# A change to a kernel

A Trainium2 kernel in raw Bass. Each change is traced through the code before it is run; then its result is given, and at the end why.

## The inputs

From the reference program:

~~~python
D_MODEL = 1024
BATCH = 1
SEQ = 256
DEPTH = 2
CTX_LEN = 256
GRID_W = 64
EPS = 1e-6
ROPE_BASE = 10000.0
Q_BLOCK = 128
MLA_HEADS = 8
MLA_Q_RANK = 384
MLA_KV_RANK = 256
MLA_NOPE = 64
MLA_ROPE = 32
MLA_V = 64
MLA_SCALE = (MLA_NOPE + MLA_ROPE) ** -0.5
GLA_HEADS = 4
GLA_DK = 64
GLA_DV = 128
GLA_GATE_RANK = 16
GLA_GATE_TAU = 16.0
GLA_CHUNK = 64
GLA_QK_W = GLA_HEADS * GLA_DK
GLA_V_W = GLA_HEADS * GLA_DV
NA_HEADS = 8
NA_HEAD_DIM = 64
NA_KH = 8
NA_KW = 16
NA_W = NA_HEADS * NA_HEAD_DIM
NA_SCALE = NA_HEAD_DIM ** -0.5
FFN_HIDDEN = ((8 * D_MODEL + 3 * 256 - 1) // (3 * 256)) * 256
N_BRANCH = 3
MLA_OUT_W = MLA_HEADS * MLA_V
A_SPLITS = (MLA_Q_RANK, MLA_KV_RANK, MLA_ROPE)
B_SPLITS = (GLA_QK_W, GLA_QK_W, GLA_V_W, GLA_V_W, GLA_GATE_RANK, GLA_GATE_RANK)
C_SPLITS = (NA_W, NA_W, NA_W)
GROUP_SPLITS = (sum(A_SPLITS), sum(B_SPLITS), sum(C_SPLITS), N_BRANCH * D_MODEL)
IN_WIDTH = sum(GROUP_SPLITS)
_first_inputs = first_inputs
HEAD_DIM = 64
WINDOW = 128
def setup_inputs(seed=0):
    out = dict(first_inputs(seed))
    for name, value in second_inputs(seed + 1).items():
        if name != "x":
            out[name + "_2"] = value
    return out
def setup_inputs(seed=0):
    import zlib
    import numpy as np
    out = dict(_drawn_inputs(seed))
    spreads = {}
    factors = {'diff_subln_g_2': 8.0, 'swa_sink_2': 8.0}
    for name, (base, spread) in spreads.items():
        noise = np.random.default_rng([zlib.crc32(name.encode()), seed]).standard_normal(out[name].shape)
        drawn = base * np.exp(spread * noise) if base else spread * noise
        out[name] = __import__('jax').numpy.asarray(drawn.astype(out[name].dtype))
    for name, factor in factors.items():
        out[name] = (out[name] * factor).astype(out[name].dtype)
    return out
~~~

## The kernel

This version passes the check below. Parts that the changes do not touch are left out, as marked.

~~~python
import math
from contextlib import ExitStack, contextmanager
import numpy as np
import concourse.bass as bass
from concourse import mybir
F32, F32R, BF16, I32 = mybir.dt.float32, mybir.dt.float32r, mybir.dt.bfloat16, mybir.dt.int32
ALU, ACT, AX = mybir.AluOpType, mybir.ActivationFunctionType, mybir.AxisListType
P = 128
D, KD = 1024, 8
S, T = 256, 512
L = 2
QR, KVR, NOPE, ROPE, HD = 384, 256, 64, 32, 64
# ... lines 13 to 82 left out
    def tick(self, label=None, by=1):
        self.count += by
        if label is not None:
            self.marks[label] = (self.count, 0, 1)
        return self.sem, by
    def mark(self, label):
        self.marks[label] = (self.count, 0, 1)
    def at(self, label, turn=None):
        if self.known is None:
            return self.sem, 1
        base, per, n = self.known[label]
        if turn is None:
            return self.sem, base + per * (n - 1)
        return self.sem, turn * per + base if per else base
def program(nc, a, out, known):
    signals = {}
    with ExitStack() as stack:
# ... lines 100 to 116 left out
        pe_done, act_done = signal("pe_done"), signal("act_done")
        dve_done, pool_done = signal("dve_done"), signal("pool_done")
# ... lines 119 to 131 left out
        def at(offset, name, shape, dt=F32):
            n = int(np.prod(shape[1:])) * (2 if dt == BF16 else 4)
            t = nc.alloc_sbuf_tensor_at(name, shape, dt, offset=offset)
            return t, offset + ((n + 31) // 32) * 32
# ... lines 136 to 148 left out
        eps = sb("eps", [P, 3])
# ... lines 150 to 159 left out
        modt, _ = at(y_at, "modt", [P, 48 * P])
        gates, _ = at(y_at - 3 * T * 4, "gates", [P, 3, T])
# ... lines 162 to 166 left out
        psum = stack.enter_context(nc.psum_tensor("psum", [P, 8, 512], F32))
        bank = [psum[:, b, :] for b in range(8)]
# ... lines 169 to 184 left out
        ytok, _ = at(y_at + 4 * T * 4, "ytok", [P, 4, 512])
        downs, _ = at(o_att, "downs", [P, 5, T])
        rt, _ = at(y_at + 8 * T * 4, "rt", [P, S])
        st8, _ = at(y_at + 9 * T * 4, "st8", [P, 16])
# ... lines 189 to 194 left out
        ktok, _ = at(y_at + 8 * T * 4, "ktok", [P, 4, S])
# ... lines 196 to 198 left out
        expc, _ = at(y_at + 10 * T * 4, "expc", [P, 2, T])
        o_t = o
        lr, _ = at(o_t, "lr", [P, T])
        gtmp, o = at(o_t + 2048, "gtmp", [P, 512])
        attm, o = at(o, "attm", [P, 512])
        state, _ = at(y_at - 2 * T * 4, "state", [P, 2, 2, S])
# ... lines 205 to 209 left out
        nk, o = at(o, "nk", [P, 4, T])
# ... lines 211 to 213 left out
        nst, o = at(o, "nst", [P, 16])
# ... lines 215 to 221 left out
        yl, _ = at(y_at, "yl", [P, 12, T], F32R)
        h_n, _ = at(scratch, "h_n", [P, 3, T])
# ... lines 224 to 231 left out
        subln, o = at(o, "subln", [P, L, P])
# ... lines 233 to 240 left out
        apt, o = at(o, "apt", [P, 2, S])
        ast, o = at(o, "ast", [P, 24])
        ytok2, _ = at(y_at + 14 * S * 4, "ytok2", [P, 2, D])
        ed, o = at(o, "ed", [P, 2, T])
        top = max(top, o)
        f2, _ = at(y_at, "f2", [P, 14, S])
# ... lines 247 to 252 stand in the diff
            name, l_ = tag
            return 24 * l_ + 8 * ("ffn1", "out2", "ffn2").index(name)
# ... lines 255 to 284 left out
        def line(*panels):
            first = len(sizes)
            segments.append((1, first, list(panels)))
            sizes.extend(s for s, _ in panels)
            return first
        def loop(turns, *panels):
            first = len(sizes)
            segments.append((turns, first, list(panels)))
            sizes.extend(s for _ in range(turns) for s, _ in panels)
# ... lines 294 to 343 left out
        def split_act(act, p0, per=0, it=0, turns=1):
# ... lines 345 to 351 left out
            act.activation(whi[slot][:, 0:size], raw[slot][:, 0:size], ACT.Copy).then_inc(hi_ready, 1)
# ... lines 353 to 390 left out
        def act_squares(act, tag, srcs, cols, eps_i, n_feat, bk, ready):
# ... lines 392 to 397 left out
            act.activation(stat[:, cols], bank[bk][:, cols], ACT.Sqrt, bias=eps[:, eps_i:eps_i + 1],
                           scale=1.0 / n_feat).then_inc(*act_done.tick((tag, "std")))
        def dve_rstd(dve, tag, cols):
            dve.wait_ge(*act_done.at((tag, "std")))
            dve.reciprocal(stat[:, cols], stat[:, cols]).then_inc(*dve_done.tick((tag, "rstd")))
            dve.wait_ge(*dve_done.at((tag, "rstd")))
# ... lines 404 to 412 left out
        def _(pe):
# ... lines 414 to 453 left out
            def generic_t(l_tag, p, toks, g0, banks=(4, 5, 6, 7)):
# ... lines 455 to 463 left out
                    else:
                        m.then_inc(*pe_done.tick((l_tag, "mm", g)))
# ... lines 466 to 496 stand in the diff
                for i, t in enumerate(toks):
                    for b in range(n_tiles // 4):
# ... lines 499 to 505 left out
            def ffn(tag, p0, t0, cols, last=False, fresh=None):
                if fresh is not None:
                    pe.wait_ge(*dve_done.at((fresh, "rstd")))
# ... lines 509 to 548 left out
            for l in range(L):
# ... lines 550 to 616 left out
                raw_items = mla_items(l)
# ... lines 618 to 632 left out
                items = [dict(nk=nk, dv=64, scores=mla_scores(hd, q, k0, nk), p=lambda j: pr[:, j % 2, :],
                              pt=lambda j: prt[:, j % 2, :],
# ... lines 635 to 753 left out
                na_list = sorted(raw_items, key=lambda x: (x[1], x[0]))
                items = [dict(nk=n_, dv=64, scores=na_scores(hd, q, k0, n_), p=lambda j: npr[:, j % 2, :],
                              pt=lambda j: nprt[:, j % 2, :],
# ... lines 757 to 823 left out
            for l in range(L):
                for which in (1, 2):
                    if which == 2:
# ... lines 827 to 864 left out
                        def diff_scores(hd, q):
                            def run(b, b2):
                                for c in range(2):
                                    m = pe.matmul((b, b2)[c][:, 0:S], f2[64 * c:64 * c + 64, hd, P * q:P * q + P],
# ... lines 869 to 876 left out
                        items = [dict(nk=S, dv=P, diff=True, scores=diff_scores(hd, q), p=lambda j: ap_[:, j % 2, :],
                                      pt=lambda j: apt[:, j % 2, :], v=[dvt[:, c, P * hd:P * hd + P] for c in range(2)])
                                 for hd in range(4) for q in range(2)]
                        items += [dict(nk=S, dv=64, scores=swa_scores(hd, q), p=lambda j: ap_[:, j % 2, :],
                                       pt=lambda j: apt[:, j % 2, :],
                                       v=[dvt[:, c, 512 + 64 * (hd // 4):576 + 64 * (hd // 4)] for c in range(2)])
                                  for hd in range(8) for q in range(2)]
                        attend(tg, items, lambda n: None)
# ... lines 885 to 887 left out
                        stage(pe, "pe", tg, ("att2", l))
# ... lines 889 to 916 left out
        def _(act):
# ... lines 918 to 923 left out
            for v in range(2):
                m = act.activation(ch[:, :, v], sq[:, 0, 8 * v:8 * v + 8], ACT.Copy)
# ... lines 926 to 929 left out
            def norm_hi(tag, nk, src, dst, parts, rdy):
                for k in range(nk):
                    act.wait_ge(*dve_done.at((tag, "t", k)))
                    for cols, bias in parts(k):
                        if bias is None:
                            m = act.activation(dst(k, cols), src(k, cols), ACT.Copy)
                        else:
                            m = act.activation(dst(k, cols), src(k, cols), ACT.Identity, bias=bias)
# ... lines 938 to 944 stand in the diff
                        act.wait_ge(*dve_done.at((tag, "max", n)))
                        if it_.get("diff"):
# ... lines 947 to 969 stand in the diff
                    step(p, per, it, turns)
                    act.wait_ge(panel_used, it * per + (p + 1))
# ... lines 972 to 975 left out
                    act.activation(hidh[:, s_, c, :], hidf[:, c, :], ACT.Copy).then_inc(hid_hi, 1)
# ... lines 977 to 990 left out
            for l in range(L):
# ... lines 992 to 1012 left out
                for name, n_, c_, off, bk, dst in (("q", 3, slice(0, TM), 0, 6, qdh), ("kv", 2, slice(0, T), 3, 5, kvh)):
                    t2 = (tg, name)
                    act.wait_ge(*dve_done.at((tg, "ev", 5)))
                    for k in range(n_):
# ... lines 1017 to 1019 left out
                    act.wait_ge(*pe_done.at((t2, "sum", n_ - 1)))
                    act.activation(stat[:, c_], bank[bk][:, c_], ACT.Sqrt, bias=eps[:, 0:1],
                                   scale=1.0 / (P * n_)).then_inc(*act_done.tick((t2, "std")))
                    for k in range(n_):
                        act.wait_ge(*dve_done.at((t2, "t", k)))
                        act.activation(dst[:, k, c_], downs[:, off + k, c_], ACT.Copy).then_inc(*act_done.tick((t2, "hi", k)))
                raw_items = mla_items(l)
                per = len(raw_items) // HEADS
                def q_evac(hd):
# ... lines 1029 to 1032 left out
                    act.activation(qt[0:QH, hd % 2, 0:TM], bank[6][0:QH, 0:TM], ACT.Copy, scale=MLA_SCALE
# ... lines 1034 to 1036 left out
                def hook(n):
                    if n % per == 1 and n // per + 1 < HEADS:
                        q_evac(n // per + 1)
# ... lines 1040 to 1046 stand in the diff
                tg = ("gla", l)
                p0 = base["gla", l]
                stage(act, "act", tg, ("mla", l))
                for j in range(5):
                    step(p0 + j)
                for t in range(4):
                    act.wait_ge(*dve_done.at((tg, "negabs", t)))
                    act.activation(expc[:, 0, :], gtmp[:], ACT.Exp).then_inc(*act_done.tick((tg, "zexp", t)))
                    act.wait_ge(*act_done.at((tg, "zexp", t)))
                    act.activation(expc[:, 1, :], expc[:, 0, :], ACT.Ln, bias=1.0).then_inc(*act_done.tick((tg, "ln", t)))
                    act.wait_ge(*dve_done.at((tg, "la", t)))
                for d, dn in enumerate("fb"):
# ... lines 1059 to 1062 left out
                    for f in range(2):
                        act.wait_ge(*pe_done.at((dt_, "cum", f)))
                        act.activation(expc[:, f, :], bank[4 + f], ACT.Exp).then_inc(*act_done.tick((dt_, "expp", f)))
                        act.activation(kinv[:, f, :], bank[4 + f], ACT.Exp, scale=-1.0).then_inc(*act_done.tick((dt_, "expn", f)))
                    for t in range(4):
                        act.wait_ge(*pe_done.at((dt_, "rem", t)))
                        act.activation(kend[:, t, :], bank[6 + t % 2][:, 0:S], ACT.Exp).then_inc(*act_done.tick((dt_, "rem", t)))
# ... lines 1070 to 1077 left out
                for i in range(OT):
                    if i:
                        act.wait_ge(*act_done.at((tg, "ss", i - 1, 3)))
                    for hd in range(4):
                        act.activation(expc[:, 0, P * hd:P * hd + P], bank[i][:, P * hd:P * hd + P], ACT.Square,
                                       accum_out=gst[:, 4 * i + hd:4 * i + hd + 1]).then_inc(*act_done.tick((tg, "ss", i, hd)))
                act.wait_ge(*act_done.at((tg, "ss", OT - 1, 3)))
                act.activation(gst[:, 0:4 * OT], gst[:, 0:4 * OT], ACT.Sqrt, bias=eps[:, 0:1], scale=1.0 / P
# ... lines 1086 to 1094 left out
                na_list = sorted(raw_items, key=lambda x: (x[1], x[0]))
                def turned(i):
                    act.wait_ge(*pe_done.at((tg, "turn", i)))
                    act.activation(y[:, 8:12, P * i:P * i + P], bank[6].rearrange("p (c n) -> p c n", c=4), ACT.Copy
                                   ).then_inc(*act_done.tick((tg, "turned", i)))
                def na_hook(n):
# ... lines 1101 to 1107 stand in the diff
                tg = ("merge", l)
                p0 = base["merge", l]
                stage(act, "act", tg, ("na", l))
                for k in range(12):
                    m = act.activation(yh[:, k, 0:TM], y[:, k, 0:TM], ACT.Copy)
# ... lines 1113 to 1130 left out
                for k in range(8):
                    act.activation(xh[:, k, 0:TM], mf[:, k, 0:TM], ACT.Copy).then_inc(*act_done.tick((tg, "mh", k)))
# ... lines 1133 to 1153 left out
            act.activation(ast[:, 0:2 * L], ast[:, 0:2 * L], ACT.Exp).then_inc(*act_done.tick("lam exp"))
            act_squares(act, "final", [h[:, k, 0:S] for k in range(8)], slice(0, S), 0, D, 6, lambda k: None)
            for k in range(8):
                act.wait_ge(*dve_done.at(("final", "t", k)))
                act.activation(xh[:, k, 0:S], h[:, k, 0:S], ACT.Copy).then_inc(*act_done.tick(("final", "hi", k)))
            end("act", "block2")
            prev = "block2"
            def layer_norm_act(tg):
                act.wait_ge(*pe_done.at((tg, "mean", 7)))
                act.activation(rtmp[:, 0, :], bank[ln_bank(tg)][:, 0:S], ACT.Copy, scale=1.0 / D
# ... lines 1164 to 1166 left out
                for k in range(8):
                    act.wait_ge(*dve_done.at((tg, "t", k)))
                    act.activation(xh[:, k, 0:S], h[:, k, 0:S], ACT.Identity, bias=col("ln_b_2", ln_col(tg) + k)
                                   ).then_inc(*act_done.tick((tg, "hi", k)))
            for l in range(L):
                for which in (1, 2):
                    if which == 2:
# ... lines 1174 to 1176 left out
                            step(base[tg] + j)
                        end("act", tg)
# ... lines 1179 to 1189 stand in the diff
                        for i in range(2):
                            for hd in range(4):
# ... lines 1192 to 1200 stand in the diff
                                g = 2 * i + b
                                act.wait_ge(*pe_done.at(((tg, "y"), "turn", g)))
                                act.activation(xh[:, 4 * b:4 * b + 4, P * i:P * i + P], bank[6 + g % 2].rearrange("p (c n) -> p c n", c=4),
                                               ACT.Copy).then_inc(*act_done.tick((tg, "turned hi", g)))
                        end("act", tg)
                        tg = ("out2", l)
                        stage(act, "act", tg, ("att2", l))
# ... lines 1208 to 1223 left out
        def _(dve):
# ... lines 1225 to 1243 left out
            def modulated_norm(tg, l, tile0, cols_n):
                w = "norm1_w" if tile0 == 0 else "norm2_w"
                for v in range(2):
                    m = dve.scalar_tensor_tensor(mul[:, v, :], mod[:, 2 * l + v, tile0 + 8:tile0 + 16], 1.0,
                                                 par[:, PAR[w][0] + 8 * l:PAR[w][0] + 8 * l + 8], ALU.add, ALU.mult)
# ... lines 1249 to 1251 left out
                for k in range(9):
                    if k < 8:
                        if k >= 3:
                            dve.wait_ge(*dve_done.at((tg, "lo", k - 3)))
                        for kind, c in KINDS[:cols_n // S]:
                            m = dve.scalar_tensor_tensor(h_n[:, k % 3, c], h[:, k, c], mul[:, kind, k:k + 1], stat[:, c],
                                                         ALU.mult, ALU.mult)
                        m.then_inc(*dve_done.tick((tg, "t", k)))
                    if k:
                        j = k - 1
                        dve.wait_ge(*act_done.at((tg, "hi", j)))
                        for kind, c in KINDS[:cols_n // S]:
# ... lines 1264 to 1286 stand in the diff
                            dve.wait_ge(*dve_done.at((tag, "m0", n)))
                            dve.tensor_scalar(it_["st"](n, 0), it_["st"](n, 0), it_["sink"], -1.0, ALU.max, ALU.mult
                                              ).then_inc(*dve_done.tick((tag, "max", n)))
                        else:
                            dve.tensor_reduce(it_["st"](n, 0), b[:, 0:it_["nk"]], AX.X, ALU.max, negate=True
                                              ).then_inc(*dve_done.tick((tag, "max", n)))
                    if 1 <= n <= N and items[n - 1].get("diff"):
                        j = n - 1
                        it_ = items[j]
                        dve.wait_ge(*act_done.at((tag, "exp", j)))
                        dve.reciprocal(it_["st2"](j, 2), it_["st2"](j, 2)).then_inc(*dve_done.tick((tag, "r", j)))
# ... lines 1298 to 1300 left out
                        dve.tensor_tensor(it_["st"](j, 3), it_["st"](j, 3), it_["neglam"], ALU.mult)
                        dve.tensor_scalar(it_["p"](j), it_["e"](j)[:, 0:S], it_["st"](j, 2), None, ALU.mult
                                          ).then_inc(*dve_done.tick((tag, "a0", j)))
# ... lines 1304 to 1316 stand in the diff
                            dve.wait_ge(*act_done.at((tag, "sink", j)))
                            dve.tensor_tensor(it_["st"](j, 2), it_["st"](j, 2), it_["st"](j, 3), ALU.add
                                              ).then_inc(*dve_done.tick((tag, "den", j)))
                            dve.wait_ge(*dve_done.at((tag, "den", j)))
# ... lines 1321 to 1327 stand in the diff
                    step(p, per, it, turns)
                    dve.wait_ge(silu_done, it * nstep + (t + 1))
                    if t >= 2:
                        dve.wait_ge(hid_hi, it * nstep + (t - 1))
                    dve.tensor_tensor(hidf[:, c, :], sg[:, c, :], bank[4 + c][:, S:2 * S], ALU.mult).then_inc(hid_done, 1)
# ... lines 1333 to 1354 left out
            for l in range(L):
# ... lines 1356 to 1403 left out
                def rope(dst, rot, label):
                    dve.tensor_tensor(rt[R, :], rot, sin1, ALU.mult)
                    dve.tensor_tensor(dst, dst, cos1, ALU.mult).then_inc(*dve_done.tick((label, "c")))
# ... lines 1407 to 1410 left out
                for name, n_, c_, off, hi_, lo_, w in (("q", 3, slice(0, TM), 0, qdh, qdl, "mla_q_norm_w"),
# ... lines 1412 to 1414 left out
                    for k in range(n_):
                        dve.scalar_tensor_tensor(downs[:, off + k, c_], downs[:, off + k, c_], col(w, n_ * l + k), stat[:, c_],
                                                 ALU.mult, ALU.mult).then_inc(*dve_done.tick((t2, "t", k)))
                    for k in range(n_):
# ... lines 1419 to 1425 left out
                raw_items = mla_items(l)
                per = len(raw_items) // HEADS
# ... lines 1428 to 1437 left out
                def hook(n):
                    if n % per == 1 and n // per + 1 < HEADS:
                        heads(n // per + 1)
# ... lines 1441 to 1447 stand in the diff
                    dve_done.mark(((tg, "y"), "ready", i))
                turn_evac((tg, "y"), range(OT), lambda i, b, src: dve.tensor_copy(y[:, 0:4, P * i:P * i + P], src))
# ... lines 1450 to 1454 left out
                for j in range(5):
                    step(p0 + j)
                    n = (2, 2, 4, 4, 1)[j]
                    for i in range(n):
                        product(dve, tg, p0 + j, i, n, g)
                        b = bank[4 + g % 4]
                        if j == 0:
                            m = dve.tensor_scalar(gq[:, i, :], b, 64 ** -0.5, None, ALU.mult)
# ... lines 1463 to 1470 left out
                for t in range(4):
# ... lines 1472 to 1475 left out
                    dve.scalar_tensor_tensor(gtmp[:], la[:, t, :], 2.0, zb, ALU.mult, ALU.subtract).then_inc(*dve_done.tick((tg, "negabs", t)))
# ... lines 1477 to 1480 left out
                for d, dn in enumerate("fb"):
# ... lines 1482 to 1486 left out
                    for f in range(2):
                        dve.wait_ge(*act_done.at((dt_, "expp", f)))
                        dve.tensor_tensor(qdec[:, f, :], gq[:, f, :], expc[:, f, :], ALU.mult)
                        dve.wait_ge(*act_done.at((dt_, "expn", f)))
                        m = dve.tensor_tensor(kinv[:, f, :], gk[:, f, :], kinv[:, f, :], ALU.mult)
                    m.then_inc(*dve_done.tick((dt_, "kinv")))
                    for t in range(4):
                        dve.wait_ge(*act_done.at((dt_, "rem", t)))
                        dve.tensor_tensor(kend[:, t, :], kend[:, t, :], ktok[:, t, :], ALU.mult).then_inc(*dve_done.tick((dt_, "kend", t)))
# ... lines 1496 to 1506 left out
                    for n, chunk in enumerate(order):
# ... lines 1508 to 1513 left out
                        for f in range(2):
                            for b in range(2):
                                q = slice(64 * b, 64 * b + 64)
                                m = dve.scalar_tensor_tensor(state[q, (n + 1) % 2, f, P * b:P * b + P], state[q, n % 2, f, P * b:P * b + P],
                                                             expc[q, f, c_:c_ + 1], bank[4 + n % 2][q, P * f:P * f + P], ALU.mult, ALU.add)
# ... lines 1519 to 1522 left out
                dve.reciprocal(gst[:, 0:4 * OT], gst[:, 0:4 * OT]).then_inc(*dve_done.tick((tg, "grstd")))
                dve.wait_ge(*dve_done.at((tg, "grstd")))
                for i in range(OT):
                    for hd in range(4):
                        m = dve.scalar_tensor_tensor(gv[:, i, P * hd:P * hd + P], bank[i][:, P * hd:P * hd + P],
                                                     gst[:, 4 * i + hd:4 * i + hd + 1], gln[:, l, :], ALU.mult, ALU.mult)
# ... lines 1529 to 1531 left out
                    dve.tensor_tensor(gv[:, i, :], gv[:, i, :], la[:, i, :], ALU.mult).then_inc(*dve_done.tick(((tg, "y"), "ready", i)))
# ... lines 1533 to 1540 left out
                for j in range(6):
                    step(p0 + j)
                    n = 2 if j < 4 else 4
                    for i in range(n):
                        product(dve, tg, p0 + j, i, n, g)
                        b = bank[4 + g % 4]
                        if j < 2:
                            m = dve.tensor_scalar(nq[:, 2 * j + i, 0:TM], b[:, 0:TM], HD ** -0.5, None, ALU.mult)
# ... lines 1549 to 1553 left out
                        g += 1
                na_list = sorted(raw_items, key=lambda x: (x[1], x[0]))
# ... lines 1556 to 1562 stand in the diff
                def pre_y(j):
                    if j % HEADS == 0 and j:
                        dve.wait_ge(*pe_done.at((tg, "turn", j // HEADS - 1)))
                attend(tg, items, pre_y=pre_y)
# ... lines 1567 to 1575 left out
                with repeat(dve, 8) as it:
# ... lines 1577 to 1580 left out
                    dve.tensor_tensor(mt[:, 0, c], gates[:, 0, c], bank[3][:, c], ALU.mult)
                    dve.tensor_tensor(mt[:, 1, c], gates[:, 1, c], bank[4][:, c], ALU.mult).then_inc(*dve_done.tick((tg, "ab")))
                    step(p0 + 2, 3, it, 8)
                    dve.wait_ge(panel_used, it * 3 + (p0 + 3))
                    dve.tensor_tensor(mt[:, 2, c], gates[:, 2, c], bank[5][:, c], ALU.mult)
# ... lines 1586 to 1596 left out
                for j in range(4):
                    step(base[tg] + j)
                    for i in range(2):
                        g = 2 * j + i
                        product(dve, tg, base[tg] + j, i, 2, g)
                        for kind, cc in KINDS[:TM // S]:
                            m = dve.scalar_tensor_tensor(h[:, g, cc], bank[4 + g % 4][:, cc], mod[:, 2 * l + kind, 16 + g:17 + g],
                                                         h[:, g, cc], ALU.mult, ALU.add)
# ... lines 1605 to 1610 left out
                for part in range(TM // S):
# ... lines 1612 to 1616 left out
                    for k in range(8):
                        cc = KINDS[part][1]
                        dve.scalar_tensor_tensor(h[:, k, cc], bank[k // 2][:, S * (k % 2):S * (k % 2) + S],
                                                 mod[:, 2 * l + part, 40 + k:41 + k], h[:, k, cc], ALU.mult, ALU.add
# ... lines 1621 to 1627 left out
            dve.tensor_scalar(ang[:, 2, :], ang[:, 2, :], const2("inv"), None, ALU.mult).then_inc(*dve_done.tick("ang"))
# ... lines 1629 to 1635 left out
            for n in range(2):
                dve.tensor_scalar(rtmp[:, 1, :], ang[:, 2, :], 1.0 / TWO_PI, 0.25 * n, ALU.mult, ALU.add).then_inc(*dve_done.tick(("u", n)))
# ... lines 1638 to 1641 left out
                for i, c_ in enumerate((P1, P2, P3)):
                    dve.scalar_tensor_tensor(ang[:, n, :], rtmp[:, 1, :], -c_, src, ALU.mult, ALU.add).then_inc(*dve_done.tick(("less", n, i)))
# ... lines 1644 to 1650 left out
            for l in range(L):
                for c_ in range(2):
                    dve.tensor_tensor(ltmp(l, c_), lamv[:, l, 2 * c_, :], lamv[:, l, 2 * c_ + 1, :], ALU.mult
                                      ).then_inc(*dve_done.tick(("lam", l, c_)))
                    dve.wait_ge(*dve_done.at(("lam", l, c_)))
                    dve.tensor_reduce(ast[:, 2 * l + c_:2 * l + c_ + 1], ltmp(l, c_), AX.X, ALU.add
                                      ).then_inc(*dve_done.tick("lam dots" if (l, c_) == (L - 1, 1) else None))
            dve.wait_ge(*act_done.at("lam exp"))
            for l in range(L):
                lambda_init = 0.8 - 0.6 * math.exp(-0.3 * l)
                dve.scalar_tensor_tensor(lam[:, l:l + 1], ast[:, 2 * l + 1:2 * l + 2], -lambda_init, ast[:, 2 * l:2 * l + 1],
                                         ALU.add, ALU.subtract)
                dve.tensor_scalar(subln[:, l, :], subln[:, l, :], 1.0 - lambda_init, None, ALU.mult).then_inc(*dve_done.tick(("lam", l)))
            dve_rstd(dve, "final", slice(0, S))
            for k in range(9):
                if k < 8:
                    dve.scalar_tensor_tensor(h[:, k, 0:S], h[:, k, 0:S], col("final_norm_w", k), stat[:, 0:S], ALU.mult, ALU.mult
# ... lines 1668 to 1674 left out
            def layer_norm_dve(tg):
# ... lines 1676 to 1679 left out
                for k in range(9):
                    if k < 8:
                        dve.scalar_tensor_tensor(h[:, k, 0:S], h[:, k, 0:S], col("ln_g_2", ln_col(tg) + k), stat[:, 0:S], ALU.mult, ALU.mult
# ... lines 1683 to 1688 left out
            for l in range(L):
                for which in (1, 2):
                    if which == 2:
# ... lines 1692 to 1695 left out
                        for j in range(9):
                            step(p0 + j)
                            n = 3 if j == 8 else 2
                            for i in range(n):
# ... lines 1700 to 1711 left out
                                dve.tensor_scalar(dst, src, sc, None, ALU.mult).then_inc(*dve_done.tick((tg, "ev", g)))
                                g += 1
                        for i in range(13):
                            dve.wait_ge(*pe_done.at((tg, "rot", i)))
                            dve.tensor_tensor(rtmp[:, i % 2, :], bank[i % 2][:, 0:S], sin2[:], ALU.mult)
                            dve.tensor_tensor(f2[:, i, :], f2[:, i, :], cos2[:], ALU.mult).then_inc(*dve_done.tick((tg, "cos", i)))
# ... lines 1718 to 1720 left out
                        dve.tensor_copy(f2[:, 13, :], bank[2][:, 0:S]).then_inc(*dve_done.tick((tg, "swap")))
                        end("dve", tg)
# ... lines 1723 to 1731 stand in the diff
                                 for hd in range(4) for q in range(2)]
                        items += [dict(nk=S, dv=64, st=st, sink=sink[:, l, hd:hd + 1], bias=cst2[:, o_ + S * q:o_ + S * q + S],
                                       bias_cols=(0, S), y=ytok2[:, q, 512 + 64 * hd:576 + 64 * hd])
# ... lines 1735 to 1746 stand in the diff
                            dst = slice(4 * b, 4 * b + 4)
                            return dve.tensor_tensor(xl[:, dst, P * i:P * i + P], src, xh[:, dst, P * i:P * i + P].bitcast(F32), ALU.subtract)
# ... lines 1749 to 1751 left out
                        stage(dve, "dve", tg, ("att2", l))
                        dve_done.mark((tg, "ml"))
                        dve.wait_ge(*pool_done.at((("ffn1", l), "h", 7)))
                        for j in range(4):
                            step(base[tg] + j)
                            for i in range(2):
                                g = 2 * j + i
                                product(dve, tg, base[tg] + j, i, 2, g)
                                dve.scalar_tensor_tensor(h[:, g, 0:S], h[:, g, 0:S], ALPHA, bank[4 + g % 4][:, 0:S], ALU.mult, ALU.add
# ... lines 1761 to 1773 left out
                    for k in range(8):
                        dve.scalar_tensor_tensor(h[:, k, 0:S], h[:, k, 0:S], 2 * ALPHA, bank[k // 2][:, S * (k % 2):S * (k % 2) + S],
                                                 ALU.mult, ALU.add).then_inc(*dve_done.tick((tg, "u", k)))
# ... lines 1777 to 1785 left out
        def _(pool):
# ... lines 1787 to 1789 left out
            pool.memset(eps[:, 0:1], EPS1)
            pool.memset(eps[:, 1:2], EPS2)
            pool.memset(eps[:, 2:3], 4 * EPS2)
# ... lines 1793 to 1815 left out
            for l in range(L):
# ... lines 1817 to 1855 left out
                pool.wait_ge(*bias_loaded.at(("bias", l)))
                pool.wait_ge(lo_ready_pool, p0 + 2)
                for r in range(2):
# ... lines 1859 to 1862 left out
                    pool.affine_select(b[:, :, 16:64], b[:, :, 16:64], pattern=[[0, 48], [-1, 48]], compare_op=ALU.is_ge, fill=NEG,
                                       base=-9, channel_multiplier=1).then_inc(*pool_done.tick((tg, "bias", r)))
                    pool.wait_ge(*pool_done.at((tg, "bias", r)))
# ... lines 1866 to 1903 left out
        def _(sp):
# ... lines 1905 to 1989 left out
def kernel(**inputs):
# ... lines 1991 to 2000 left out
    _, known = build(None)
    nc, _ = build(known)
    return run_bass_kernel_spmd(nc, [arrays], core_ids=[0]).results[0]["out"]
~~~

## The check

Each version is built for the chip and then run in the instruction-level simulator with its race detector on. The run must end, and the outputs must be finite and agree with the reference within bounds. A version can fail by a data race, a semaphore race, a deadlock, NaN or inf, wrong values, a read of memory that it has not written, or a refusal by the build. The simulator fills memory that was never written with NaN and refuses most reads of bytes that still belong to an earlier tile.

## Change 1, to the kernel above

~~~diff
--- before.py
+++ after.py
@@ -247,6 +247,12 @@
         assert top <= nc.sbuf_usable_end, (top, nc.sbuf_usable_end)
         def prd(j):
             return ed[:, j % 2, :]
+        def score_banks(n):
+            return bank[n % 3], bank[(6, 7, 3)[n % 3]]
+        def turned_at(tag, j, nk):
+            return bank[4][:, S * (j % 2):S * (j % 2) + nk] if tag[0] == "att2" else bank[3 + j % 2][:, 0:nk]
+        def out_at(j, dv):
+            return bank[5][:, P * (j % 4):P * (j % 4) + dv]
         def ln_bank(tag):
             return 2 if tag[0] == "out2" else 6
         def ln_col(tag):
@@ -466,31 +472,31 @@
                 return g0 + len(toks)
             def attend(tag, items, prep):
                 N = len(items)
-                for n in range(N + 2):
+                for n in range(N + 3):
                     if n < N:
                         prep(n)
                         it_ = items[n]
-                        if n >= 2:
-                            pe.wait_ge(*act_done.at((tag, "exp", n - 2)))
-                        m = it_["scores"](bank[n % 2], bank[6 + n % 2]) if it_.get("diff") else it_["scores"](bank[n % 2])
+                        if n >= 3:
+                            pe.wait_ge(*act_done.at((tag, "exp", n - 3)))
+                        m = it_["scores"](*score_banks(n)) if it_.get("diff") else it_["scores"](score_banks(n)[0])
                         m.then_inc(*pe_done.tick((tag, "s", n)))
-                    if 1 <= n <= N:
-                        j = n - 1
+                    if 2 <= n <= N + 1:
+                        j = n - 2
                         pe.wait_ge(*(act_done if not items[j].get("diff") else dve_done).at((tag, "exp", j)))
                         if j >= 2:
                             pe.wait_ge(*act_done.at((tag, "pt", j - 2)))
                         for c in range(items[j]["nk"] // P):
-                            m = pe.transpose(bank[2 + j % 2][:, c * P:(c + 1) * P],
+                            m = pe.transpose(turned_at(tag, j, items[j]["nk"])[:, c * P:(c + 1) * P],
                                              items[j]["p"](j)[:, c * P:(c + 1) * P], ident)
                         m.then_inc(*pe_done.tick((tag, "t", j)))
-                    if n >= 2:
-                        j = n - 2
+                    if n >= 3:
+                        j = n - 3
                         pe.wait_ge(*act_done.at((tag, "pt", j)))
-                        if j >= 2:
-                            pe.wait_ge(*dve_done.at((tag, "y", j - 2)))
+                        if j >= 4:
+                            pe.wait_ge(*dve_done.at((tag, "y", j - 4)))
                         nkt = items[j]["nk"] // P
                         for c in range(nkt):
-                            m = pe.matmul(bank[4 + j % 2][:, 0:items[j]["dv"]], items[j]["pt"](j)[:, c * P:(c + 1) * P],
+                            m = pe.matmul(out_at(j, items[j]["dv"]), items[j]["pt"](j)[:, c * P:(c + 1) * P],
                                           items[j]["v"][c], start=c == 0, stop=c == nkt - 1)
                         m.then_inc(*pe_done.tick((tag, "o", j)))
             def turn_y(tag, toks, src, n_tiles=4, engine=None):
@@ -938,7 +944,7 @@
                     m.then_inc(*act_done.tick((tag, "hi", k)))
             def attend(tag, items, hooks=lambda n: None):
                 N = len(items)
-                for n in range(N + 1):
+                for n in range(N + 2):
                     if n < N:
                         hooks(n)
                         it_ = items[n]
@@ -947,23 +953,23 @@
                             if n >= 2:
                                 act.wait_ge(*dve_done.at((tag, "exp", n - 2)))
                             for c in range(2):
-                                m = act.activation(it_["e"](n)[:, S * c:S * c + S], bank[n % 2 + 6 * c][:, 0:S], ACT.Exp,
+                                m = act.activation(it_["e"](n)[:, S * c:S * c + S], score_banks(n)[c][:, 0:S], ACT.Exp,
                                                    bias=it_["st"](n, c), accum_out=it_["st"](n, 2 + c))
                         else:
                             if n >= 2:
                                 act.wait_ge(*pe_done.at((tag, "t", n - 2)))
-                            m = act.activation(it_["p"](n), bank[n % 2][:, 0:it_["nk"]], ACT.Exp,
+                            m = act.activation(it_["p"](n), score_banks(n)[0][:, 0:it_["nk"]], ACT.Exp,
                                                bias=it_["st"](n, 0), accum_out=it_["st"](n, 2))
                         m.then_inc(*act_done.tick((tag, "exp", n)))
                         if it_.get("sink") is not None:
                             act.activation(it_["st"](n, 3), it_["sink"], ACT.Exp, bias=it_["st"](n, 0)
                                            ).then_inc(*act_done.tick((tag, "sink", n)))
-                    if n >= 1:
-                        j = n - 1
+                    if n >= 2:
+                        j = n - 2
                         act.wait_ge(*pe_done.at((tag, "t", j)))
                         if j >= 2:
                             act.wait_ge(*pe_done.at((tag, "o", j - 2)))
-                        act.activation(items[j]["pt"](j), bank[2 + j % 2][:, 0:items[j]["nk"]], ACT.Copy
+                        act.activation(items[j]["pt"](j), turned_at(tag, j, items[j]["nk"]), ACT.Copy
                                        ).then_inc(*act_done.tick((tag, "pt", j)))
             def ffn(tag, p0, t0, last=False):
                 def hidden(c, p, per, it, t, nstep, s_, turns):
@@ -1040,7 +1046,7 @@
                         if n // per + 1 == 4:
                             step(p0 + 5)
                 items = [dict(nk=n_, p=lambda j, n_=n_: pr[:, j % 2, 0:n_], pt=lambda j, n_=n_: prt[:, j % 2, 0:n_],
-                              st=lambda j, c: st8[:, 4 * (j % 3) + c:4 * (j % 3) + c + 1]) for _, _, _, n_ in raw_items]
+                              st=lambda j, c: st8[:, 4 * (j % 4) + c:4 * (j % 4) + c + 1]) for _, _, _, n_ in raw_items]
                 attend(tg, items, hook)
                 step(p0 + 6)
                 end("act", tg)
@@ -1101,7 +1107,7 @@
                     if n % HEADS == 5 and n >= HEADS:
                         turned(n // HEADS - 1)
                 items = [dict(nk=n_, p=lambda j, n_=n_: npr[:, j % 2, 0:n_], pt=lambda j, n_=n_: nprt[:, j % 2, 0:n_],
-                              st=lambda j, c: nst[:, 4 * (j % 3) + c:4 * (j % 3) + c + 1]) for _, _, _, n_ in na_list]
+                              st=lambda j, c: nst[:, 4 * (j % 4) + c:4 * (j % 4) + c + 1]) for _, _, _, n_ in na_list]
                 attend(tg, items, na_hook)
                 turned(OT - 1)
                 end("act", tg)
@@ -1179,11 +1185,11 @@
                         tg = ("att2", l)
                         stage(act, "act", tg, ("win2", l))
                         items = [dict(nk=S, diff=True, p=lambda j: ap_[:, j % 2, 0:S], e=lambda j: ap_[:, j % 2, :],
-                                      pt=lambda j: apt[:, j % 2, :], st=lambda j, c: ast[:, 4 * (j % 3) + c:4 * (j % 3) + c + 1])
+                                      pt=lambda j: apt[:, j % 2, :], st=lambda j, c: ast[:, 4 * (j % 4) + c:4 * (j % 4) + c + 1])
                                  for _ in range(8)]
                         items = [dict(i_, e=lambda j: prd(j)) for i_ in items]
                         items += [dict(nk=S, p=lambda j: ap_[:, j % 2, 0:S], pt=lambda j: apt[:, j % 2, :], sink=sink[:, l, hd:hd + 1],
-                                       st=lambda j, c: ast[:, 4 * (j % 3) + c:4 * (j % 3) + c + 1])
+                                       st=lambda j, c: ast[:, 4 * (j % 4) + c:4 * (j % 4) + c + 1])
                                   for hd in range(8) for _ in range(2)]
                         attend(tg, items)
                         act.wait_ge(*dve_done.at((tg, "y", 7)))
@@ -1192,9 +1198,9 @@
                                 if i or hd:
                                     act.wait_ge(*act_done.at((tg, "ss", i, hd - 1) if hd else (tg, "ss", 0, 3)))
                                 act.activation(rtmp[:, 0, 0:P], ytok2[:, i, P * hd:P * hd + P], ACT.Square,
-                                               accum_out=ast[:, 12 + 4 * i + hd:13 + 4 * i + hd]).then_inc(*act_done.tick((tg, "ss", i, hd)))
+                                               accum_out=ast[:, 16 + 4 * i + hd:17 + 4 * i + hd]).then_inc(*act_done.tick((tg, "ss", i, hd)))
                         act.wait_ge(*act_done.at((tg, "ss", 1, 3)))
-                        act.activation(ast[:, 12:20], ast[:, 12:20], ACT.Sqrt, bias=eps[:, 1:2], scale=1.0 / P
+                        act.activation(ast[:, 16:24], ast[:, 16:24], ACT.Sqrt, bias=eps[:, 1:2], scale=1.0 / P
                                        ).then_inc(*act_done.tick((tg, "std")))
                         for i in range(2):
                             for b in range(2):
@@ -1264,23 +1270,23 @@
                             m = dve.scalar_tensor_tensor(xl[:, j, c], h_n[:, j % 3, c], mod[:, 2 * l + kind, tile0 + j:tile0 + j + 1],
                                                          xh[:, j, c].bitcast(F32), ALU.add, ALU.subtract)
                         m.then_inc(*dve_done.tick((tg, "lo", j)))
-            def attend(tag, items, hook=lambda n: None, pre=None, pre_y=lambda j: None):
+            def attend(tag, items, hook=lambda n: None, pre_y=lambda j: None):
                 N = len(items)
-                for n in range(N + 2):
+                for n in range(N + 3):
                     if n < N:
                         hook(n)
                         it_ = items[n]
                         dve.wait_ge(*pe_done.at((tag, "s", n)))
-                        b = bank[n % 2]
+                        b, b2 = score_banks(n)
                         if it_.get("bias") is not None:
                             c0, c1 = it_["bias_cols"]
                             dve.tensor_tensor(b[:, c0:c1], b[:, c0:c1], it_["bias"], ALU.add).then_inc(*dve_done.tick((tag, "biased", n)))
                             dve.wait_ge(*dve_done.at((tag, "biased", n)))
-                        if n >= 3:
-                            dve.wait_ge(*dve_done.at((tag, "y", n - 3)))
+                        if n >= 4:
+                            dve.wait_ge(*dve_done.at((tag, "y", n - 4)))
                         if it_.get("diff"):
                             dve.tensor_reduce(it_["st"](n, 0), b[:, 0:S], AX.X, ALU.max, negate=True)
-                            dve.tensor_reduce(it_["st"](n, 1), bank[6 + n % 2][:, 0:S], AX.X, ALU.max, negate=True
+                            dve.tensor_reduce(it_["st"](n, 1), b2[:, 0:S], AX.X, ALU.max, negate=True
                                               ).then_inc(*dve_done.tick((tag, "max", n)))
                         elif it_.get("sink") is not None:
                             dve.tensor_reduce(it_["st"](n, 0), b[:, 0:it_["nk"]], AX.X, ALU.max).then_inc(*dve_done.tick((tag, "m0", n)))
@@ -1304,13 +1310,13 @@
                         dve.wait_ge(*dve_done.at((tag, "a0", j)))
                         dve.scalar_tensor_tensor(it_["p"](j), it_["e"](j)[:, S:2 * S], it_["st"](j, 3), it_["p"](j), ALU.mult, ALU.add
                                                  ).then_inc(*dve_done.tick((tag, "exp", j)))
-                    if n >= 2:
-                        j = n - 2
+                    if n >= 3:
+                        j = n - 3
                         it_ = items[j]
                         pre_y(j)
                         if it_.get("diff"):
                             dve.wait_ge(*pe_done.at((tag, "o", j)))
-                            dve.tensor_copy(it_["y"], bank[4 + j % 2][:, 0:it_["dv"]]).then_inc(*dve_done.tick((tag, "y", j)))
+                            dve.tensor_copy(it_["y"], out_at(j, it_["dv"])).then_inc(*dve_done.tick((tag, "y", j)))
                             continue
                         dve.wait_ge(*act_done.at((tag, "exp", j)))
                         if it_.get("sink") is not None:
@@ -1321,7 +1327,7 @@
                         dve.reciprocal(it_["st"](j, 2), it_["st"](j, 2)).then_inc(*dve_done.tick((tag, "r", j)))
                         dve.wait_ge(*dve_done.at((tag, "r", j)))
                         dve.wait_ge(*pe_done.at((tag, "o", j)))
-                        dve.tensor_scalar(it_["y"], bank[4 + j % 2][:, 0:64], it_["st"](j, 2), None, ALU.mult
+                        dve.tensor_scalar(it_["y"], out_at(j, 64), it_["st"](j, 2), None, ALU.mult
                                           ).then_inc(*dve_done.tick((tag, "y", j)))
             def ffn(tag, p0, t0, last=False):
                 def hidden(c, p, per, it, t, nstep, s_, turns):
@@ -1441,7 +1447,7 @@
                         if n // per + 1 == 4:
                             step(p0 + 5)
                 items = [dict(nk=n_, dv=64, y=ytok[:, q, 64 * hd:64 * hd + 64],
-                              st=lambda j, c: st8[:, 4 * (j % 3) + c:4 * (j % 3) + c + 1]) for hd, q, _, n_ in raw_items]
+                              st=lambda j, c: st8[:, 4 * (j % 4) + c:4 * (j % 4) + c + 1]) for hd, q, _, n_ in raw_items]
                 attend(tg, items, hook)
                 step(p0 + 6)
                 for i in range(OT):
@@ -1556,7 +1562,7 @@
                 dve.wait_ge(*pool_done.at((tg, "bias", 1)))
                 items = [dict(nk=n_, dv=64, y=nytok[:, 0, 64 * hd:64 * hd + 64],
                               bias=nbias[:, hd, 2 - 2 * q:6 - 2 * q, :] if q < 2 else None, bias_cols=(0, S),
-                              st=lambda j, c: nst[:, 4 * (j % 3) + c:4 * (j % 3) + c + 1]) for hd, q, _, n_ in na_list]
+                              st=lambda j, c: nst[:, 4 * (j % 4) + c:4 * (j % 4) + c + 1]) for hd, q, _, n_ in na_list]
                 for i_ in items:
                     if i_["bias"] is not None:
                         i_["bias"] = i_["bias"].rearrange("p a b -> p (a b)")
@@ -1723,9 +1729,9 @@
                         tg = ("att2", l)
                         stage(dve, "dve", tg, ("win2", l))
                         def st(j, c):
-                            return ast[:, 4 * (j % 3) + c:4 * (j % 3) + c + 1]
+                            return ast[:, 4 * (j % 4) + c:4 * (j % 4) + c + 1]
                         def st2(j, c):
-                            return ast[:, 4 * (j % 3) + c:4 * (j % 3) + c + 2]
+                            return ast[:, 4 * (j % 4) + c:4 * (j % 4) + c + 2]
                         o_ = CONST["band"][0] - N_CONST1
                         items = [dict(nk=S, dv=P, diff=True, st=st, st2=st2, neglam=lam[:, l:l + 1], e=prd,
                                       p=lambda j: ap_[:, j % 2, 0:S], y=ytok2[:, q, P * hd:P * hd + P])
@@ -1735,12 +1741,12 @@
                                   for hd in range(8) for q in range(2)]
                         attend(tg, items)
                         dve.wait_ge(*act_done.at((tg, "std")))
-                        dve.reciprocal(ast[:, 12:20], ast[:, 12:20]).then_inc(*dve_done.tick((tg, "rstd")))
+                        dve.reciprocal(ast[:, 16:24], ast[:, 16:24]).then_inc(*dve_done.tick((tg, "rstd")))
                         dve.wait_ge(*dve_done.at((tg, "rstd")))
                         for i in range(2):
                             for hd in range(4):
                                 v = ytok2[:, i, P * hd:P * hd + P]
-                                m = dve.scalar_tensor_tensor(v, v, ast[:, 12 + 4 * i + hd:13 + 4 * i + hd], subln[:, l, :], ALU.mult, ALU.mult)
+                                m = dve.scalar_tensor_tensor(v, v, ast[:, 16 + 4 * i + hd:17 + 4 * i + hd], subln[:, l, :], ALU.mult, ALU.mult)
                             m.then_inc(*dve_done.tick(((tg, "y"), "ready", i)))
                         def write(i, b, src):
                             dve.wait_ge(*act_done.at((tg, "turned hi", 2 * i + b)))
~~~

### Trace

1. The diff, hunk by hunk.
- Helpers: `score_banks(n)` gives `bank[n % 3]` and `bank[(6, 7, 3)[n % 3]]`. `turned_at` gives halves of `bank[4]` for "att2", else `bank[3 + j % 2]`. `out_at` gives four 128-column slices of `bank[5]`.
- PE `attend`: N+3 trips; scores wait on "exp" n-3; transposes lag 2; output matmuls lag 3 and wait on "y" j-4.
- ACT `attend`: N+2 trips; exp reads `score_banks`; the "pt" copy lags 2 and reads `turned_at`.
- `st8`, `nst`, `ast` on ACT and DVE: slot `j % 4`.
- The "ss"/"std"/"rstd" columns move from `ast[:, 12:20]` to `ast[:, 16:24]`.
- DVE `attend`: drops `pre`; N+3 trips; stat reuse waits on "y" n-4; the y step lags 3 and reads `out_at`.

2. Sizes. `4 * (j % 4) + c` peaks at 15, and `st8` and `nst` are `[P, 16]`. `st2(3, 2)` is `ast[:, 14:16]`, so `16:24` is disjoint and fits `[P, 24]`. `out_at` peaks at 384 + 128 = 512 columns. `turned_at` for "att2" peaks at 256 + 256 = 512. No SBUF is added, and all operands remain PE writes and ACT/DVE reads of PSUM. ACT and DVE agree on every moved `ast` column.

3. Can the new lags deadlock? Queue order per trip n:
- PE: s(n) [ACT exp n-3], t(n-2) [exp n-2, pt n-4], o(n-3) [pt n-3, y n-7].
- ACT: exp(n) [max n; t n-2, or DVE exp n-2 for a diff item], pt(n-2) [t n-2, o n-4].
- DVE: max(n) [s n, y n-4], diff exp(n-1) [ACT exp n-1], y(n-3) [o n-3].

Trip 5 by hand: PE s(5) needs exp(2), issued in ACT trip 2. t(3) needs exp(3), trip 3. ACT exp(5) needs t(3), which PE issues in trip 5 without needing exp(5). o(2) needs pt(2), ACT trip 4, which needs t(2) (PE trip 4) and o(0) (PE trip 3). DVE y(2) follows o(2). At the tail PE reaches j = N-1 for t at n = N+1 and for o at n = N+2; ACT reaches pt(N-1) at n = N+1; DVE reaches y(N-1) at n = N+2. No cycle appears in the printed waits. The `prep` and `hook` bodies for the PE side are left out.

4. Score bank reuse. s(n) rewrites `bank[n % 3]`, last read by DVE max(n-3) and ACT exp(n-3). `pe.wait_ge(*act_done.at((tag, "exp", n - 3)))` covers both, since ACT exp waited on "max". For diff items the second bank cycles 6, 7, 3; in "att2" neither `turned_at` (bank 4) nor `out_at` (bank 5) uses bank 3. Closed by that wait.

5. Stat slot reuse. max(n) rewrites slot `n % 4` after `dve.wait_ge(*dve_done.at((tag, "y", n - 4)))`; y(n-4) is the last reader of that slot. The four-deep ring matches the wait.

6. Does the new shared `bank[5]` keep PE and DVE apart? Before, o(j) wrote `bank[4 + j % 2]` after "y" j-2, so the reader of that bank had finished. Now every o(j) writes `bank[5]` on all 128 partitions and waits only on "y" j-4, which protects the same columns.
- j = 0: PE writes columns 0:64 in trip 3. DVE, after `dve.wait_ge(*pe_done.at((tag, "o", j)))`, reads them in its trip 3.
- j = 1: PE writes columns 128:192 in trip 4. `j >= 4` is false, so no "y" wait.

What else has PE waited on before o(1)? In trip 4, by the printed waits: ACT exp(1), ACT exp(2), pt(0), pt(1). The latest is pt(1), in ACT trip 3, which stands behind ACT's wait on "max" 3. DVE issues y(0) after max(3) in trip 3, so max(3) says nothing about y(0). For a diff item t(2) waits on DVE "exp" 2, also issued before y(0) in trip 3. Nothing orders y(0) against o(1).

A middle trip is the same: o(9) has seen at most max(11), and y(8) follows max(11) in DVE trip 11. At the last trip o(N-1) waits on y(N-5) and pt(N-1), while y(N-2) may still run.

The Trainium skill, "PSUM — Partial Sum Buffer", states that a TensorE write and a VectorE read on one bank × quadrant collide even at disjoint columns, and that PSUM must be guarded by bank and not by address. So o(j+1) and y(j) are an unordered pair on bank 5. This `attend` first runs in the "mla" stage of layer 0, given at least two items there.

7. Written-bits in bank 5. `start=c == 0` clears the bits of the whole bank, not data. The groups run one after another on PE, and the same page says matmuls start and complete in program order, so no open group loses its bits. Values are not harmed by this.

8. `bank[4]` in "att2". t(j+1) writes one half while ACT pt(j) reads the other. t(j+1) is in PE trip j+3, behind waits on ACT exp(j), pt(j-1) and exp(j+1) (for a diff item DVE "exp" j+1, which itself waits on ACT exp(j+1)). pt(j) is in ACT trip j+2, after exp(j+2), so none of those waits covers it. With j = 0: t(1) writes columns 256:512 while pt(0) reads 0:256. This is a second unordered pair on one bank, met only in the second block. Outside "att2" banks 3 and 4 alternate and the wait on "pt" j-2 closes the reuse.

9. `ap_` for diff items. DVE writes `p(j)` in slot `j % 2` in trip j+1; PE t(j-2) reads that slot in PE trip j, now after s(j). Among the printed DVE waits up to there is s(j+1) at the head of trip j+1, and PE issues s(j+1) after t(j-2); by program-order completion of matmuls this covers it for j+1 < N, which holds for all eight diff items. The lines between "r" and "a0" are left out.

10. Bank 2 now holds scores and bank 5 outputs from the first trips; their earlier users are taken to be ordered by `stage`, whose body is left out. The q projection in bank 6 is untouched by non-diff items.

11. Weighing. The build should accept the kernel, and the printed waits form no cycle. The missing order between PE o(j+1) and DVE y(j) on `bank[5]` holds on every schedule and is met first, in the first attention stage. The `bank[4]` pair in "att2" is the same kind and comes later. The forecast is a PSUM bank conflict reported as a data race.

Verdict before the run: it fails with a data race (chance of passing: 6 in 100).

### Result

The version failed with a data race.

~~~text
PsumBankConflict: PSUM bank conflict (core 0): DVE READ(psum) and the earlier PE WRITE(psum) both use PSUM bank 5, partitions 0-31, and nothing orders them: the earlier instruction is PE instruction #896 and engine DVE is only synchronized with PE instructions through #889.
Prior Instruction I-725 :  PE Matmult out=[dt.float32@psum_set+2688:[[4096, 128], [1, 64]]] in=[dt.float32@vtok_79_set+1536:[[2048, 128], [1, 64]], dt.float32@prt_88_set+896:[[1024, 128], [1, 128]]] start_tensor_calc=False stop_tensor_calc=True tile_size=(128, 128) tile_position=(0, 0)  update:S[pe_done]++1
Current Instruction I-15062 : DVE TensorScalarPtr wait:S[pe_done]>=42 out=[dt.float32@ytok_89_set:[[2048, 128], [1, 64]]] in=[dt.float32@psum_set+2560:[[4096, 128], [1, 64]], dt.float32@st8_92_set+2:[[16, 128], [1, 1]]] op0=AluOpType.mult reverse0=False op1=AluOpType.bypass reverse1=False apply_transpose=False is_tensor_scalar_addr=False is_scalar_tensor_tensor=False is_tensor_tensor_scan=False negate_second_output=False  update:S[dve_done]++1
~~~

## Trying a fix

Step 6 holds: psum+2688 is bank 5 column 128, written by `o(1)` (PE #896); psum+2560 is column 0, read by `y(0)`, synchronized only through PE #889. `o(j)` needs "y" j-1; step 8's bank 4 likewise needs "pt" j-1 in "att2".

~~~diff
--- before.py
+++ after.py
@@ -484,6 +484,7 @@
                         j = n - 2
                         pe.wait_ge(*(act_done if not items[j].get("diff") else dve_done).at((tag, "exp", j)))
-                        if j >= 2:
-                            pe.wait_ge(*act_done.at((tag, "pt", j - 2)))
+                        back = 1 if tag[0] == "att2" else 2
+                        if j >= back:
+                            pe.wait_ge(*act_done.at((tag, "pt", j - back)))
                         for c in range(items[j]["nk"] // P):
                             m = pe.transpose(turned_at(tag, j, items[j]["nk"])[:, c * P:(c + 1) * P],
@@ -493,6 +494,6 @@
                         j = n - 3
                         pe.wait_ge(*act_done.at((tag, "pt", j)))
-                        if j >= 4:
-                            pe.wait_ge(*dve_done.at((tag, "y", j - 4)))
+                        if j >= 1:
+                            pe.wait_ge(*dve_done.at((tag, "y", j - 1)))
                         nkt = items[j]["nk"] // P
                         for c in range(nkt):
~~~

Each write of bank 5 now follows the previous DVE read, and each "att2" write of bank 4 the previous ACT copy. No cycle appears: `o(j)` is in PE trip j+3, `y(j-1)` in DVE trip j+2; `t(j)` is in PE trip j+2, `pt(j-1)` in ACT trip j+1. The left-out `prep` bodies, especially the "turn" in "na" against the later y step, remain the main risk. A pass is likely. Chance of passing: 77 in 100.

The patched version passed the check.

The run confirms that the build accepts the patched version and that it ends without a race or a deadlock, in the simulator only, not on a chip. That answers the forecast's doubt about the left-out `prep` bodies. The patch cures the fault. It gives up the overlap of `o(j+1)` with `y(j)`, so the four slices no longer hold several pending outputs. The "pt" hunk was not tested alone. Items 0 and 1 are only likely: the offsets in bank 5 repeat every four items, and the order of the items in `mla_items` is left out.

## Why change 1 failed

The rule is in the message and in the Trainium skill, "PSUM — Partial Sum Buffer": two engines on one bank × quadrant collide even at disjoint columns, so the guard goes by bank × quadrant. Before the change, `bank[4 + j % 2]` with the wait on "y" j-2 met it.

The fault can strike on a chip: that page reports `PSUM_COLLISION`, status 1004, and wrong read data when the accesses overlap.

The trace in hindsight. Step 6 decided it. Three steps overstate, without bearing on the fault. Step 2 says ACT and DVE only read PSUM, but the bias add `dve.tensor_tensor(b[:, c0:c1], b[:, c0:c1], it_["bias"], ALU.add)` writes the score bank. Step 5 calls y(n-4) the last reader of the stat slot, but for diff items y is a `tensor_copy` that reads no slot; the wait still covers the slot there, since y(j) waits on o(j), which follows t(j) and its wait on DVE "exp" j. Step 10 says that `stage` orders the earlier users of bank 5, but in "na" DVE reads the products in `bank[4 + g % 4]` within the same stage, just before `attend`; o(0) comes after those reads because it waits on pt(0), which follows exp(0) and its wait on max(0), and max(0) stands behind the reads in the DVE queue.

Step 8's `bank[4]` pair was not reached in the failing run; the patched version adds a wait for it, so its failure alone is not shown. The failing run settles that the build accepts the kernel, and that the first attention stage has at least two items, which step 6 assumed. Steps 3 (`prep`, `hook`), 9 (lines between "r" and "a0") and 10 (`stage`) rested on left-out lines, and the failing run stopped before it could settle steps 3 and 9. The patched version ends with the same lags and added waits, which bears out step 3, and it keeps step 9's printed waits without a race in the simulator.

To carry over. When a change packs PSUM tiles as column slices of one bank, check that any two accesses by different engines to the same bank × quadrant are ordered, not only those to the same columns.
